# A change to a kernel

A Trainium2 kernel in raw Bass. Each change is traced through the code before it is run; then its result is given, and at the end why.

## The inputs

From the reference program:

~~~python
D_MODEL = 1024
BATCH = 1
SEQ = 256
DEPTH = 2
MEM_LEN = 256
XA_HEADS = 4
XA_HEAD_DIM = D_MODEL // XA_HEADS
D_FF = 256 * ((8 * D_MODEL // 3 + 255) // 256)
BRANCH_W = D_MODEL // 2
S5_GROUP = 16
S5_GROUPS = BRANCH_W // S5_GROUP
S5_STATE = 64
LRU_HEADS = 8
LRU_HEAD_DIM = BRANCH_W // LRU_HEADS
LRU_CONV = 4
LRU_C = 8.0
RW_HEAD_DIM = 64
RW_HEADS = BRANCH_W // RW_HEAD_DIM
RW_DECAY_RANK = 64
RW_A_RANK = 64
RW_GATE_RANK = 128
RW_COLS = 3 * BRANCH_W + RW_DECAY_RANK + RW_A_RANK + RW_GATE_RANK
N_BRANCH = 3
IN_COLS = BRANCH_W + 2 * BRANCH_W + RW_COLS + N_BRANCH * D_MODEL
IN_SPLITS = [BRANCH_W, 2 * BRANCH_W, 3 * BRANCH_W, 3 * BRANCH_W + RW_COLS]
RW_SPLITS = [BRANCH_W, 2 * BRANCH_W, 3 * BRANCH_W, 3 * BRANCH_W + RW_DECAY_RANK,
             3 * BRANCH_W + RW_DECAY_RANK + RW_A_RANK]
ALPHA = (2 * DEPTH) ** 0.25
BETA = (8 * DEPTH) ** -0.25
LN_EPS = 1e-5
RW_GN_EPS = 64e-5
kernel_name = "hybrid_s5_rglru_rwkv7_deepnorm_trunk"
~~~

The reference program's inputs, by name, type and shape:

~~~text
x: float32 [1, 256, 1024]
mem: float32 [1, 256, 1024]
ffn1_wg: float32 [2, 1024, 2816]
ffn1_wu: float32 [2, 1024, 2816]
ffn1_wd: float32 [2, 2816, 1024]
ln1_g: float32 [2, 1024]
ln1_b: float32 [2, 1024]
w_in: float32 [2, 1024, 6400]
s5_lam_re: float32 [2, 32, 64]
s5_lam_im: float32 [2, 32, 64]
s5_log_dt: float32 [2, 32]
s5_b_re: float32 [2, 32, 64, 16]
s5_b_im: float32 [2, 32, 64, 16]
s5_c_re: float32 [2, 32, 16, 64]
s5_c_im: float32 [2, 32, 16, 64]
s5_d: float32 [2, 512]
s5_glu_w1: float32 [2, 512, 1024]
s5_glu_w2: float32 [2, 512, 1024]
lru_conv_w: float32 [2, 4, 512]
lru_conv_b: float32 [2, 512]
lru_wa: float32 [2, 8, 64, 64]
lru_ba: float32 [2, 512]
lru_wx: float32 [2, 8, 64, 64]
lru_bx: float32 [2, 512]
lru_lambda: float32 [2, 512]
lru_w_out: float32 [2, 512, 1024]
rw_mu: float32 [2, 1792]
rw_w0: float32 [2, 512]
rw_w_up: float32 [2, 64, 512]
rw_a0: float32 [2, 512]
rw_a_up: float32 [2, 64, 512]
rw_g_up: float32 [2, 128, 512]
rw_k_k: float32 [2, 512]
rw_k_a: float32 [2, 512]
rw_r_k: float32 [2, 8, 64]
rw_ln_g: float32 [2, 512]
rw_ln_b: float32 [2, 512]
rw_w_out: float32 [2, 512, 1024]
mix_w_out: float32 [2, 1024, 1024]
ln2_g: float32 [2, 1024]
ln2_b: float32 [2, 1024]
xa_wq: float32 [2, 1024, 1024]
xa_wkv: float32 [2, 1024, 2048]
xa_wo: float32 [2, 1024, 1024]
ln3_g: float32 [2, 1024]
ln3_b: float32 [2, 1024]
ffn2_wg: float32 [2, 1024, 2816]
ffn2_wu: float32 [2, 1024, 2816]
ffn2_wd: float32 [2, 2816, 1024]
ln4_g: float32 [2, 1024]
ln4_b: float32 [2, 1024]
~~~

## The kernel

This version passes the check below. Parts that the changes do not touch are left out, as marked.

~~~python
from contextlib import ExitStack
import concourse.bass as bass
import numpy as np
from concourse import mybir
ALU = mybir.AluOpType
ACT = mybir.ActivationFunctionType
AX = mybir.AxisListType
F32 = mybir.dt.float32
F32R = mybir.dt.float32r
P = 128
D = 1024
T = 256
M = 256
L = 2
F = 2816
W = 512
NF = F // P
# ... lines 18 to 23 stand in the diff
NQ = NW * NC
XH = 4
RW0 = 3 * W
RWT = 14
# ... lines 28 to 37 left out
TWO_PI = 2.0 * np.pi
# ... lines 39 to 49 left out
def columns(rows, start=0):
    at, where = start, {}
# ... lines 52 to 78 left out
    return c
def ffn_items(i):
# ... lines 81 to 86 stand in the diff
            out.append((f"d{i}", j - 1))
    return out + [(f"d{i}", NF // 2 - 1)]
def plan():
    zs = [("z", j) for j in (0, 1, 6, 7, 8, 9, 10, 11, 12, 2, 3, 4, 5)]
    mid = [("gate", j) for j in range(4)] + [("w1", 0), ("w2", 0), ("w1", 1), ("w2", 1)]
# ... lines 92 to 102 stand in the diff
INDEX = {x: n for n, x in enumerate(PIECES)}
PLAIN = ("w1", "w2", "lru", "rw")
# ... lines 105 to 115 left out
ZORD = [x[1] for x in PLAN if x[0] == "z"]
def trunk(nc, io, consts, out):
    with ExitStack() as ctx:
# ... lines 119 to 129 left out
        def sem(name, n=None):
            s = nc.alloc_semaphore(name)
            per_layer[s.name] = n
            return s
        def at(s, n):
            return s, layer[0] * per_layer[s.name] + n
# ... lines 136 to 141 left out
        reg_a, a_at = sb("region_a", 6144)
        reg_r, r_at = sb("region_r", 8192)
        reg_z, _ = sb("region_z", 4 * T + RWT * (T + 1) + 4 * (T + 3) + 4 * T + 6)
        work, w_at = sb("work", 10240)
# ... lines 146 to 150 left out
        bT, _ = sb("s5_b", 2 * NW * P)
        cT, _ = sb("s5_c", 2 * NW * P)
        def view(region, at, *dims):
            n = 1
            for d in dims:
                n *= d
            v = region[:, at:at + n]
            if len(dims) == 1:
                return v
            names = "abcd"[:len(dims)]
            return v.rearrange(f"p ({' '.join(names)}) -> p {' '.join(names)}",
                               **{x: d for x, d in zip(names[1:], dims[1:])})
        def const(name):
            a, n = CCOL[name]
            return cst[:, a:a + n]
# ... lines 166 to 170 left out
        def pc(name, k=0, n=1):
            a = (PCOL_A if name in PCOL_A else PCOL_B)[name][0]
            return pcol[:, a + k:a + k + n]
# ... lines 174 to 177 left out
        merged = view(reg_a, 2048, ND, T)
        BK = view(reg_a, 4096, NW, NC, 2, C)
# ... lines 180 to 187 stand in the diff
        memT = [rounded("memT_hi", r_at, 0, ND, M), rounded("memT_lo", r_at, 2048, ND, M)]
# ... lines 189 to 194 stand in the diff
        lx = view(reg_z, LX_AT, NW, T + 3)
        ly = view(reg_z, LX_AT + NW * (T + 3), NW, T)
# ... lines 197 to 205 stand in the diff
        tmpB = view(reg_z, 3072, NQ, C)
        yT = view(reg_z, 1024, NW, T)
# ... lines 208 to 217 left out
        S0 = [view(reg_a, 5376 + 256 * i, NW, C) for i in range(2)]
        lnbc = view(work, 0, 2, D)
# ... lines 220 to 233 stand in the diff
        glu = view(work, 9216, NW, T)
        mtmp = view(reg_a, 4096, NW, T)
        col = {}
        used = [0]
        def small_cols(name, n):
            col[name] = small[:, used[0]:used[0] + n]
            used[0] += n
            return col[name]
# ... lines 242 to 244 left out
        nbias = [small_cols(f"nbias{t}", 1) for t in range(NT)]
        rstd = [small_cols(f"rstd{t}", 1) for t in range(NT)]
# ... lines 247 to 252 stand in the diff
        pC = small_cols("pC", NQ).rearrange("p (t c) -> p t c", t=NW)
        nmax, rsum, rinv = (small_cols(n, 2 * XH) for n in ("nmax", "rsum", "rinv"))
        assert used[0] <= 512
        banks = [ctx.enter_context(nc.psum_tensor(f"bank{b}", [P, 512], F32)) for b in range(8)]
        def bank(b, *dims):
            names = "abcd"[:len(dims)]
            if len(dims) <= 1:
                return banks[b][:, :]
            return banks[b][:, :].rearrange(f"p ({' '.join(names)}) -> p {' '.join(names)}",
                                            **{x: d for x, d in zip(names[1:], dims[1:])})
        def rota(kind, j, b=0):
            return ROTA_AT[((kind, j), b)] % 4
# ... lines 265 to 276 left out
        s_hh = sem("hidden_hi", NF)
        s_hl = sem("hidden_lo", NF)
# ... lines 279 to 289 left out
        s_silu = sem("silu_done", NF)
        s_h = sem("hidden_done", NF)
# ... lines 292 to 300 left out
        s_xTa = sem("xT_from_act", 8)
        s_xTd = sem("xT_from_dve", 8)
# ... lines 303 to 319 stand in the diff
        s_lg = sem("lru_gates_product", 2)
# ... lines 321 to 390 left out
        def released(item, b):
# ... lines 392 to 394 left out
            if kind in ("g1", "u1"):
# ... lines 396 to 403 stand in the diff
                return s_z, ZORD.index(j) + 1
            if kind == "gate":
# ... lines 406 to 441 left out
        def number(kind, j, m, l=None):
# ... lines 443 to 451 left out
        def split_index(kind, j, m=1, ahead=0, l=None, further=True):
# ... lines 453 to 463 left out
            def mark(self, ins, s):
                ins.then_inc(s, 1)
                self.n[s.name] = self.n.get(s.name, 0) + 1
                return self.n[s.name]
            def then(self, ins, s=None):
                s = s or self.chain
                self.eng.wait_ge(s, self.mark(ins, s))
        block = ctx.enter_context(nc.Block())
        @block.sync
        def _(sp):
# ... lines 474 to 512 left out
            def piece(l, n):
# ... lines 514 to 518 left out
                sp.dma_start(slot(raw, n % RAW, nk, cols), src).then_inc(s_w[n % RAW], 16)
            for l in range(L):
                params = parameters(l)
                if l == 0:
# ... lines 523 to 525 left out
                    for n in range(RAW, len(PIECES)):
                        piece(0, n)
                        for dst, src, s in params[4 * (n - RAW):4 * (n - RAW + 1)]:
                            sp.dma_start(dst, src).then_inc(s, 16)
                else:
                    for n in range(len(PIECES)):
                        piece(l, n)
                        for dst, src, s in params[4 * n:4 * n + 4]:
                            sp.dma_start(dst, src).then_inc(s, 16)
# ... lines 535 to 539 left out
        def _(pe):
            mm = nc.tensor.matmul
            def claim(kind, j, b=0):
                r = ROTA_AT[((kind, j), b)]
                if r >= 4:
                    pe.wait_ge(*at(*released(*ROTA[r - 4])))
                elif layer[0]:
                    s, v = released(*max((x for x in ROTA if ROTA_AT[x] % 4 == r), key=ROTA_AT.get))
                    pe.wait_ge(*at(s, v - per_layer[s.name]))
                return banks[r % 4]
# ... lines 550 to 629 left out
            def ffn(i):
                for kind, j in ffn_items(i):
                    if kind[0] in "gu":
                        if kind[0] == "g" and j == 0 and (i or layer[0]):
# ... lines 634 to 639 stand in the diff
                        pe.wait_ge(*at(s_dtx, 1))
# ... lines 641 to 643 left out
                    else:
                        if j == 0 and (i or layer[0]):
                            pe.wait_ge(*at(s_lny, 3 * NT * i))
                        pe.wait_ge(*at(s_hl, i * (NF // 2) + j + 1))
                        by_token(kind, j, hT, j == 0, j == NF // 2 - 1)
            def ln_turn(n, between=None):
                def turn(t, d):
                    return nc.tensor.transpose(banks[4 + d // 2][:, (d % 2) * T + t * P:(d % 2) * T + (t + 1) * P],
                                               xtok[:, t, d * P:(d + 1) * P], ident)
                pe.wait_ge(*at(s_lny, NT * n + NT))
                pe.wait_ge(*at(s_lnxa, NT * n + 1))
                for d in range(ND):
                    last = turn(0, d)
                last.then_inc(s_lnT, 1)
                if between:
                    between()
                pe.wait_ge(*at(s_lnx, n + 1))
                for b in (2, 3, 0, 1):
                    if b == 0:
# ... lines 663 to 675 stand in the diff
                    last = nc.tensor.transpose(banks[d // 2][:, (d % 2) * T + t * P:(d % 2) * T + (t + 1) * P],
                                               xtok[:, t, d * P:(d + 1) * P], ident)
            last.then_inc(s_preT, 1)
            pe.wait_ge(s_preX, 2)
# ... lines 680 to 730 stand in the diff
                pe.wait_ge(*at(s_y5d, NW))
                pe.wait_ge(*at(s_sq, 1))
                for h in range(2):
# ... lines 734 to 740 stand in the diff
                        pe.wait_ge(*at(s_nrm, 1))
# ... lines 742 to 919 left out
                by_channel("k", 0, memT, lambda b: pe.wait_ge(*at(s_memTl, b + 1)))
# ... lines 921 to 952 left out
                            last = nc.tensor.transpose(banks[rota("attn", h)][:, m * T + t * P:m * T + (t + 1) * P],
                                                       attn_p[:, h, t, m * P:(m + 1) * P], ident)
# ... lines 955 to 994 left out
        def _(act):
            st = Steps(act, c_act)
            def f(o, i, func, **kw):
                return nc.scalar.activation(o, i, func, **kw)
# ... lines 999 to 1022 left out
            def silu(i, j):
                hi_to(f"u{i}", j, 0)
                done_chunk(act, f"g{i}", j)
                if layer[0] or i * (NF // 2) + j >= 2:
                    act.wait_ge(*at(s_h, i * (NF // 2) + j - 1))
                st.mark(f(sil[j % 2], banks[rota(f"g{i}", j)][:, :], ACT.Silu), s_silu)
            def hidden_hi(i, j):
                hi_to(f"u{i}", j, 1, ahead=2)
                act.wait_ge(*at(s_h, i * (NF // 2) + j + 1))
                if j >= HELD:
                    done_chunk(act, f"d{i}", j - HELD)
                at_j = held("d", j)
# ... lines 1035 to 1041 stand in the diff
                st.mark(f(cosT[:, sl, :], rot[1], ACT.Sin, scale=-float(np.pi), bias=HALF_PI), s_rots)
            act.wait_ge(s_preT, 1)
# ... lines 1044 to 1047 left out
            f(xT[0][:, 0:4, :], xf[:, 0:4, :], ACT.Copy).then_inc(s_preA, 1)
            for l in range(L):
                layer[0] = l
                def prep1():
                    act.wait_ge(*at(s_pcol, 1))
                    st.mark(f(dt_, pc("log_dt", 0, NS), ACT.Exp), s_p2)
                    act.wait_ge(*at(s_p1, 1))
                    st.mark(f(u_, alam, ACT.Exp, scale=-1.0), s_p2)
                def prep2():
                    act.wait_ge(*at(s_p1, 2))
                    st.mark(f(rho, xr, ACT.Exp), s_p2)
                    st.mark(f(th, xr, ACT.Tanh, scale=0.5), s_p2)
                def prep3():
# ... lines 1061 to 1074 stand in the diff
                    for g in steps.get(j, ()):
# ... lines 1076 to 1082 stand in the diff
                    if n == 1:
                        act.wait_ge(*at(s_yrw, 1))
                    for k, x in enumerate("gb"):
                        act.dma_start(lnbc[:, k, :], io[f"ln{n + 1}_{x}"][l].unsqueeze(0).to_broadcast([P, D]))\
                            .then_inc(s_lnw, 16)
# ... lines 1088 to 1108 stand in the diff
                def gate_evac(j):
                    done_chunk(act, "gate", j)
# ... lines 1111 to 1139 left out
                for t in range(NW):
                    act.wait_ge(*at(s_y5d, t + 1))
# ... lines 1142 to 1162 left out
                def glu_sigmoid(j):
                    done_chunk(act, "w2", j)
                    for b in range(2):
                        if j:
                            act.wait_ge(*at(s_m, b + 1))
                        else:
                            act.wait_ge(*at(s_bon, 1))
# ... lines 1170 to 1176 stand in the diff
                for b in range(2):
                    st.mark(f(SV[C:P, :, 2 * b:2 * b + 2, :], bank(4 + b, 4, 2, C)[C:P], ACT.Copy), s_toke)
# ... lines 1179 to 1258 left out
                def softmax_exp(h):
                    act.wait_ge(*at(s_mx, h + 1))
                    for t in range(NT):
                        k = NT * h + t
                        ins = f(attn_p[:, h, t, :], banks[rota("attn", h)][:, t * M:(t + 1) * M], ACT.Exp, bias=nmax[:, k:k + 1],
                                scale=1.0 / 16.0, accum_out=rsum[:, k:k + 1])
# ... lines 1265 to 1320 left out
        def _(dve):
            st = Steps(dve, c_dve)
            v = nc.vector
            tt, ts, stt = v.tensor_tensor, v.tensor_scalar, v.scalar_tensor_tensor
            lo_at = [0]
            def lo_to(kind, j, m=1, ahead=0, l=None, further=True):
                while lo_at[0] <= split_index(kind, j, m, ahead, l, further):
                    i = lo_at[0]
                    if LO_AT[SPLITS[i]][0] == "dve":
                        dve.wait_ge(s_hi, i + 1)
                        n = SPLITS[i]
                        st.mark(tt(lo_flat(n), raw_flat(n), hi_flat(i), ALU.subtract), s_lo["dve"])
                    lo_at[0] += 1
            def ln(n, kind, j, scale, after, within=(), between=()):
# ... lines 1335 to 1371 left out
                for b in range(2, 4):
                    sl = slice(2 * b, 2 * b + 2)
                    st.then(affine(xf, b))
                    st.mark(tt(xT[1][:, sl, :], xf[:, sl, :], xT[0][:, sl, :], ALU.subtract), s_xTd)
            def hidden(i, j):
                lo_to(f"u{i}", j, 1, 1)
                dve.wait_ge(*at(s_silu, i * (NF // 2) + j + 1))
                if layer[0] or i * (NF // 2) + j >= 2:
                    dve.wait_ge(*at(s_hl, i * (NF // 2) + j - 1))
# ... lines 1381 to 1389 left out
            tt(xT[1][:, 4:8, :], xf[:, 4:8, :], xT[0][:, 4:8, :], ALU.subtract).then_inc(s_preX, 1)
# ... lines 1391 to 1397 left out
            def prep_a():
# ... lines 1399 to 1403 left out
                st.then(ts(rnd, rnd, MAGIC, None, ALU.subtract))
# ... lines 1405 to 1411 stand in the diff
                st.then(v.reciprocal(w_, w_))
# ... lines 1413 to 1424 left out
            def prep_b():
# ... lines 1426 to 1431 left out
                st.then(stt(nre, t1, -2.0, t2, ALU.mult, ALU.add))
# ... lines 1433 to 1438 stand in the diff
                st.then(v.reciprocal(den, den))
# ... lines 1440 to 1443 left out
                st.then(tt(fr, t1, den, ALU.mult))
# ... lines 1445 to 1455 stand in the diff
                st.then(ts(rot[1], rot[1], MAGIC, None, ALU.subtract))
                st.then(tt(rot[0], rot[0], rot[1], ALU.subtract), s_rot)
# ... lines 1458 to 1464 stand in the diff
                st.then(stt(rot[2], sinT[:, sl, :], -2.0, sinT[:, sl, :], ALU.mult, ALU.mult))
                st.then(stt(sinT[:, sl, :], sinT[:, sl, :], 2.0, cosT[:, sl, :], ALU.mult, ALU.mult), s_rot)
                st.then(ts(cosT[:, sl, :], rot[2], 1.0, None, ALU.add), s_rot)
            for l in range(L):
                layer[0] = l
                for j in range(NF // 2):
                    lo_to("g0", j, 0)
                    if j == 2:
# ... lines 1473 to 1514 stand in the diff
                    for t in range(n):
# ... lines 1516 to 1527 left out
                dve.wait_ge(*at(s_z, 9))
# ... lines 1529 to 1534 stand in the diff
                shift(6, 2)
# ... lines 1536 to 1580 left out
                dve.wait_ge(*at(s_y5d, NW))
# ... lines 1582 to 1601 left out
                def merge(k):
                    j, b = (k % 4) // 2, k % 2
                    sl = slice(2 * (k % 4), 2 * (k % 4) + 2)
# ... lines 1605 to 1616 left out
                    st.then(tt(merged[:, sl, :], merged[:, sl, :], tmp, ALU.add), s_m)
# ... lines 1618 to 1624 stand in the diff
                for b in range(2, 4):
                    st.mark(v.tensor_copy(SV[C:P, :, 2 * b:2 * b + 2, :], bank(4 + b, 4, 2, C)[C:P]), s_tokv)
                G4 = G.rearrange("p (q h) s -> p q h s", h=2)
                for g in range(4):
                    dve.wait_ge(*at(s_G, g + 1))
                    for par in range(2):
                        st.mark(tt(G4[:, 4 * g:4 * g + 4, par, :], bank(4 + 2 * (g % 2) + par, 4, P),
                                   const("maskG").unsqueeze(1).to_broadcast([P, 4, P]), ALU.mult), s_Ge)
# ... lines 1633 to 1639 stand in the diff
                        src = bank(4 + 2 * par + hf, 8, C)[r]
# ... lines 1641 to 1648 left out
                for b in range(2):
                    sl = slice(8 * b, 8 * b + 8)
# ... lines 1651 to 1658 left out
                for i in range(5):
                    for b in range(2):
                        dve.wait_ge(*at(s_WY, 2 * i + b + 1))
                        m = const(f"off{2 << i}").unsqueeze(1).to_broadcast([P, 8, C])
                        sl = slice(8 * b, 8 * b + 8)
# ... lines 1664 to 1672 left out
                for c in range(NC):
# ... lines 1674 to 1677 left out
                    if c < NC - 1:
                        dve.wait_ge(*at(s_Sn, c + 1))
                        pcb = pC[:, :, c:c + 1].to_broadcast([P, NW, C])
                        src, new = bank(7, 2, NW, C)[:, 0], S0[(c + 1) % 2]
# ... lines 1682 to 1693 left out
                for b in range(4):
                    dve.wait_ge(*at(s_memTe, b + 1))
                    sl = slice(2 * b, 2 * b + 2)
# ... lines 1697 to 1710 left out
                def merged_lo(j):
                    dve.wait_ge(*at(s_mh, j + 1))
                    sl = slice(2 * j, 2 * j + 2)
# ... lines 1714 to 1732 left out
                    st.then(v.tensor_reduce(nmax[:, k], bank(rota("attn", h), NT, M), AX.X, ALU.max))
# ... lines 1734 to 1742 left out
                def o_evac(h):
                    dve.wait_ge(*at(s_o, h + 1))
                    dve.wait_ge(*at(s_oh, h + 1))
                    sl = slice(2 * h, 2 * h + 2)
# ... lines 1747 to 1777 left out
        def _(pool):
            st = Steps(pool, c_pool)
            g = nc.gpsimd
            tt = g.tensor_tensor
            g.memset(wgate[:, :], 0.0).then_inc(s_zero, 1)
            def ln(n, first=None):
                final = n == 3 and layer[0] == L - 1
                if first:
# ... lines 1786 to 1796 left out
                for b in range(2):
                    pool.wait_ge(*at(s_xTa, 2 * n + b + 1))
                    sl = slice(2 * b, 2 * b + 2)
# ... lines 1800 to 1812 left out
            def hidden_lo(i, j):
                pool.wait_ge(*at(s_hh, i * (NF // 2) + j + 1))
                at_j = held("d", j)
                hi, lo = (x[:, at_j:at_j + 2, :].rearrange("p a t -> p (a t)") for x in hT)
                st.mark(tt(lo, htmp[j % 2], hi, ALU.subtract), s_hl)
            pool.wait_ge(s_preA, 2)
            tt(xT[1][:, 0:4, :], xf[:, 0:4, :], xT[0][:, 0:4, :], ALU.subtract).then_inc(s_preX, 1)
            pool.wait_ge(s_preX, 2)
            piece_lo("g0", 0, 0, 0)
            for l in range(L):
# ... lines 1823 to 1826 left out
                g.tensor_copy(prow[r0:r0 + NS, 0, :].rearrange("s (g q) -> s g q", g=2),
                              dt_raw[r0:r0 + NS, :].unsqueeze(2).to_broadcast([NS, 2, 64])).then_inc(s_dtx, 1)
                pool.wait_ge(*at(s_dtx, 1))
# ... lines 1830 to 1872 stand in the diff
                pool.wait_ge(*at(s_ops, 1))
# ... lines 1874 to 1877 left out
                for i in range(6):
# ... lines 1879 to 1881 left out
                    for b in range(2):
                        sl = slice(8 * b, 8 * b + 8)
# ... lines 1884 to 1924 left out
~~~

## The check

Each version is built for the chip and then run in the instruction-level simulator with its race detector on. The run must end, and the outputs must be finite and agree with the reference within bounds. A version can fail by a data race, a semaphore race, a deadlock, NaN or inf, wrong values, a read of memory that it has not written, or a refusal by the build. The simulator fills memory that was never written with NaN and refuses most reads of bytes that still belong to an earlier tile.

## Change 1, to the kernel above

~~~diff
--- before.py
+++ after.py
@@ -18,6 +18,7 @@
 ND = D // P
 NW = W // P
 NT = T // P
+H = T // 2
 NS = 16
 C = 64
 NC = T // C
@@ -81,6 +82,8 @@
     out = []
     for j in range(NF // 2):
         out += [(f"g{i}", j), (f"u{i}", j)]
+        if i == 0 and j == 8:
+            out.append(("cT", 0))
         if i == 0 and j == 1:
             out.append(("rowsT", 0))
         if j >= 1:
@@ -92,11 +95,11 @@
     mid += [("gate", j) for j in range(4, 8)] + [("lru", 0), ("lru", 1)] + [("gate", j) for j in range(8, 12)]
     mid += [("memT", 0)] + [("k", j) for j in range(4)] + [("v", 0), ("rw", 0), ("rw", 1), ("v", 1)]
     mid += [("mix", j) for j in range(4)] + [("v", 2), ("v", 3)]
-    out = ffn_items(0) + [("bcT", 0)] + zs + mid + [("q", j) for j in range(4)] + [("attn", h) for h in range(XH)]
+    out = ffn_items(0) + [("bT", 0), zs[0], ("k0", 0)] + zs[1:] + mid + [("q", j) for j in range(4)] + [("attn", h) for h in range(XH)]
     return out + [("wo", j) for j in range(4)] + ffn_items(1)
-BANKS_OF = {"rowsT": 1, "memT": 4, "bcT": 4, "g0": 1, "u0": 1, "g1": 1, "u1": 1, "z": 1, "gate": 1, "w1": 2, "w2": 2,
+BANKS_OF = {"rowsT": 1, "memT": 4, "cT": 2, "bT": 4, "k0": 1, "g0": 1, "u0": 1, "g1": 1, "u1": 1, "z": 1, "gate": 1, "w1": 2, "w2": 2,
             "lru": 2, "rw": 2, "k": 1, "v": 1, "q": 1, "attn": 1}
-NOT_WEIGHTS = ("attn", "rowsT", "bcT", "memT")
+NOT_WEIGHTS = ("attn", "rowsT", "cT", "bT", "k0", "memT")
 PLAN = plan()
 FFN_KINDS = "gud"
 PIECES = [(kind, j, m) for kind, j in PLAN if kind not in NOT_WEIGHTS for m in range(2)]
@@ -180,8 +183,12 @@
         attn_p = view(reg_a, 0, XH, NT, M)
         attn_pT = view(reg_a, 2048, XH, 2, T)
         oT = [rounded("oT_hi", a_at, 4096, ND, T), rounded("oT_lo", w_at, 8192, ND, T)]
-        cosT = view(reg_r, 0, NS, T)
-        sinT = view(reg_r, 4096, NS, T)
+        cosT = view(reg_r, 0, NS, H)
+        sinT = view(reg_r, 2048, NS, H)
+        bT1 = reg_r[:, 4096:5120]
+        cT1 = reg_r[:, 5120:6144]
+        cN = [view(reg_r, 6144 + 512 * i, NW, P) for i in range(2)]
+        k0T = view(reg_r, 7168, NW, 32)
         G = view(reg_r, 0, NQ * 2, P)
         BKtok = view(reg_r, 4096, NQ, P)
         SV = view(reg_r, 6144, NC, 8, C)
@@ -189,6 +196,7 @@
         kmT = view(reg_r, 4096, ND, M)
         vm = view(reg_r, 6144, 2, D)
         zu = view(reg_z, 0, NW, T)
+        zu2 = view(reg_z, 0, NW, H, 2)
         zrw = view(reg_z, 1024, RWT, T + 1)
         V_AT = 1024 + 8 * (T + 1)
         LX_AT = 1024 + RWT * (T + 1)
@@ -197,9 +205,9 @@
         memtok = view(reg_z, LX_AT, 2, D)
         b_raw = [view(reg_z, 256 * i, NS, 16) for i in range(2)]
         c_raw = [view(reg_z, 512 + 256 * i, NW, C) for i in range(2)]
-        b_bd = [view(reg_z, 1024 + 512 * i, NW, P) for i in range(2)]
+        b_bd = [view(reg_a, 2048 + 512 * i, NW, P) for i in range(4)]
         c_bd = [view(reg_z, 2048 + 512 * i, NW, P) for i in range(2)]
-        rot = [view(reg_z, 3072 + 1024 * i, 4, T) for i in range(3)]
+        rot = [view(reg_z, 3072 + 1024 * i, NS // 2, H) for i in range(3)]
         prow = view(reg_z, 6144, 2, P)
         Wst = view(reg_z, 1024, NQ, C)
         Ysb = view(reg_z, 2048, NQ, C)
@@ -220,14 +228,14 @@
         sil = [view(work, 4096 + 512 * i, 512) for i in range(2)]
         htmp = [view(work, 5120 + 512 * i, 512) for i in range(2)]
         bt_tmp = [view(work, 8192 + 256 * i, NS, 16) for i in range(2)]
+        c_tmp = [view(work, 8704 + 512 * i, NS, 32) for i in range(2)]
         xf = view(work, 6144, ND, T)
         qT = view(work, 4096, ND, T)
         merged_r = [rounded("merged_hi", w_at, 5120, ND, T), rounded("merged_lo", w_at, 7168, ND, T)]
-        s5m = view(work, 0, 2, 2, T)
-        s5v = view(work, 1024, 2, T)
-        s5z = [view(work, 1536 + 512 * i, 2, T) for i in range(2)]
-        s5n = view(work, 2560, 2, 2, T)
-        s5s = [view(work, 3584 + 512 * i, 2, T) for i in range(2)]
+        s5m = view(work, 0, 2, 2, 2, H)
+        s5w = view(work, 1024, 2, 2, H)
+        s5z = view(work, 1536, 2, 2, H)
+        s5n = [[view(work, (2048, 6144)[i] + 1024 * b, 2, 2, 2, H) for b in range(2)] for i in range(2)]
         kk = view(work, 3072, NW, T)
         kk_sq = view(work, 0, NW, T)
         kk_norm = view(work, 1024, NW, T)
@@ -247,6 +255,7 @@
         dt_, xr, rho, th, em, den = (small_cols(n, NS) for n in ("dt", "xr", "rho", "th", "em", "den"))
         ang, rnd, phi, s1, c1, aab = (small_cols(n, NS) for n in ("ang", "rnd", "phi", "s1", "c1", "aab"))
         nre, nim, fr, fi, t1, t2 = (small_cols(n, NS) for n in ("nre", "nim", "fr", "fi", "t1", "t2"))
+        lbr, rho2, fr1, fi1 = (small_cols(n, NS) for n in ("lbr", "rho2", "fr1", "fi1"))
         dt_raw = small_cols("dt_raw", 2)
         u_, w_, w2_, pl = (small_cols(n, NW) for n in ("u", "w", "w2", "pl"))
         sp8, sp8n, omka, alam = (small_cols(n, NW) for n in ("sp8", "sp8n", "omka", "alam"))
@@ -303,17 +312,18 @@
         s_xg = sem("x_tok_gain_applied", 16)
         s_p1 = sem("prep_dve", 4)
         s_p2 = sem("prep_act", 6)
-        s_p3 = sem("prep_pool", 5)
-        s_bcT = sem("bc_turned", 4)
-        s_bce = sem("bc_evac_act", 4)
-        s_rot = sem("rotation_dve", 16)
-        s_rots = sem("rotation_act", 8)
+        s_p3 = sem("prep_pool", 7)
+        s_bcT = sem("bc_turned", 6)
+        s_bce = sem("bc_evac_act", 7)
+        s_rot = sem("rotation_dve", 8)
+        s_rots = sem("rotation_act", 4)
         s_z = sem("z_evacuated", 13)
-        s_bu = sem("s5_bu", 16)
-        s_fwd = sem("s5_rotated", 16)
-        s_scan = sem("s5_scanned", 16)
-        s_back = sem("s5_rotated_back", 16)
-        s_y5 = sem("s5_y", 16)
+        s_k0 = sem("s5_k0_product", 1)
+        s_c1 = sem("s5_c_next", 2)
+        s_bu = sem("s5_bu", 8)
+        s_fwd = sem("s5_rotated", 8)
+        s_back = sem("s5_rotated_back", 8)
+        s_y5 = sem("s5_y", 4)
         s_y5d = sem("s5_y_plus_du", 4)
         s_ys5 = sem("s5_gelu", 4)
         s_conv = sem("lru_conv", 4)
@@ -396,8 +406,12 @@
                 return s_h, NF // 2 + j + 1
             if kind == "rowsT":
                 return s_pcol, 1
-            if kind == "bcT":
-                return (s_bce, b + 1)
+            if kind == "cT":
+                return s_bce, b + 1
+            if kind == "bT":
+                return s_bce, 2 + b + 1
+            if kind == "k0":
+                return s_bce, 7
             if kind == "memT":
                 return s_memTl, b + 1
             if kind == "z":
@@ -634,6 +648,8 @@
                             first_chunk(kind, j, 2 if i else -1)
                         else:
                             by_channel(kind, j, xT)
+                    elif kind == "cT":
+                        turn_bc("cT", (0, 1))
                     elif kind == "rowsT":
                         o = claim("rowsT", 0)
                         pe.wait_ge(*at(s_par, 16 * N_PAR_DMA))
@@ -663,13 +679,22 @@
                         pe.wait_ge(*at(s_lnxa, NT * n + 2))
                     turn(1, 2 * b)
                     turn(1, 2 * b + 1).then_inc(s_lnT, 1)
-            def turn_bc(bs):
+            def turn_bc(kind, bs):
                 for b in bs:
-                    o, src = claim("bcT", 0, b), (b_bd + c_bd)[b]
-                    pe.wait_ge(*at(s_p3, b + 1))
+                    o, src = claim(kind, 0, b), (c_bd if kind == "cT" else b_bd)[b]
+                    pe.wait_ge(*at(s_p3, b + 1 + (2 if kind == "bT" else 0)))
                     for t in range(NW):
                         last = nc.tensor.transpose(o[:, t * P:(t + 1) * P], src[:, t, :], ident)
                     last.then_inc(s_bcT, 1)
+            def s5_k0():
+                o = claim("k0", 0)
+                for t in range(NW):
+                    for i in range(2):
+                        for q in range(4):
+                            c = slice(32 * q, 32 * q + 32)
+                            last = mm(o[c, 32 * t:32 * t + 32], b_bd[i][:, t, c], view(cT, 512 * i, NW, P)[:, t, c],
+                                      start=(t == 0 and i == 0), stop=(i == 1), skip_group_check=True)
+                last.then_inc(s_k0, 1)
             pe.wait_ge(s_pre, 32)
             for t in range(NT):
                 for d in range(ND):
@@ -680,51 +705,72 @@
             for l in range(L):
                 layer[0] = l
                 ffn(0)
-                turn_bc((0, 1))
-                ln_turn(0, lambda: turn_bc((2, 3)))
+                turn_bc("bT", (0, 1))
+                ln_turn(0, lambda: turn_bc("bT", (2, 3)))
                 zq = list(ZORD)
                 def z_chunk():
                     if len(zq) == len(ZORD):
                         first_chunk("z", zq.pop(0), 0)
                     else:
                         by_channel("z", zq.pop(0), xT)
-                def s5_in(s):
-                    t, q = s // 4, s % 4
-                    if s == 0:
+                def s5_in(t):
+                    if t == 0:
                         pe.wait_ge(*at(s_z, 2))
-                        pe.wait_ge(*at(s_bce, 4))
+                        pe.wait_ge(*at(s_bce, 6))
                         pe.wait_ge(*at(s_lny, 2))
-                    if s >= 2:
-                        pe.wait_ge(*at(s_fwd, s - 1))
-                    o = bank(4 + s % 2, 2, T)
-                    for i in range(2):
-                        last = mm(o[:, i, :], view(bT, 512 * i, NW, P)[32 * q:32 * q + 32, t, :],
-                                  zu[32 * q:32 * q + 32, t, :], start=True, stop=True)
-                    last.then_inc(s_bu, 1)
-                def s5_out(s):
-                    t, q = s // 4, s % 4
-                    if q == 0 and t >= 2:
+                    else:
+                        pe.wait_ge(*at(s_fwd, 2 * t))
+                    for h in range(2):
+                        for i in range(2):
+                            for j, w in enumerate((bT1, bT)):
+                                for b in range(2):
+                                    r = slice(32 * (2 * h + b), 32 * (2 * h + b) + 32)
+                                    last = mm(bank(4 + b, 2, 2, H)[:, h, i, :], view(w, 512 * i, NW, P)[r, t, :],
+                                              zu2[r, t, :, j], start=(h == 0 and i == 0 and j == 0), stop=(j == 1),
+                                              skip_group_check=True)
+                                    if h == 1 and i == 1 and j == 1:
+                                        last.then_inc(s_bu, 1)
+                def s5_out(t):
+                    if t == 0:
+                        pe.wait_ge(*at(s_bce, 7))
+                        pe.wait_ge(*at(s_c1, 2))
+                    if t >= 2:
                         pe.wait_ge(*at(s_y5d, t - 1))
-                    pe.wait_ge(*at(s_back, s + 1))
-                    o = banks[6 + t % 2][32 * q:32 * q + 32, 0:T]
-                    for i in range(2):
-                        last = mm(o, view(cT, 512 * i, NW, P)[:, t, 32 * q:32 * q + 32], s5s[s % 2][:, i, :],
-                                  start=(i == 0), stop=(i == 1))
+                    pe.wait_ge(*at(s_back, 2 * t + 2))
+                    o = bank(6 + t % 2, 2, 2, H)[:, 0]
+                    def term(j, at_k, n, w, c, i, stop=False):
+                        for q in range(4):
+                            r = slice(32 * q, 32 * q + 32)
+                            last = mm(o[r, j, at_k:at_k + n], w[:, t, r], s5n[t % 2][q % 2][:, c, q // 2, i, 0:n],
+                                      start=False, stop=stop, skip_group_check=True)
+                        return last
+                    for q in range(4):
+                        r = slice(32 * q, 32 * q + 32)
+                        mm(o[r, 0, :], k0T[r, t, :], zu2[r, t, :, 0], start=True, stop=False, skip_group_check=True)
+                    for j in range(2):
+                        at_k, n = (1, H - 1) if j == 0 else (0, H)
+                        cr, ci = (view((cT1, cT)[j], 512 * i, NW, P) for i in range(2))
+                        term(j, at_k, n, cr, 0, 0)
+                        term(j, at_k, n, cN[1 - j], 1, 1)
+                        term(j, at_k, n, ci, 1, 0)
+                        last = term(j, at_k, n, ci, 0, 1, True)
                     last.then_inc(s_y5, 1)
                 z_chunk()
+                s5_k0()
                 z_chunk()
                 s5_in(0)
-                s5_in(1)
-                for s in range(NS):
-                    if s % 2 == 0:
+                for step in (("in", 1), None, ("out", 0), ("in", 2), None, ("out", 1), ("in", 3), None, ("out", 2), None):
+                    if step is None or step[0] == "in" and step[1] == 1:
                         z_chunk()
-                    if s >= 1:
-                        s5_out(s - 1)
-                    if s + 2 < NS:
-                        s5_in(s + 2)
+                    if step is None:
+                        z_chunk()
+                    elif step[0] == "in":
+                        s5_in(step[1])
+                    else:
+                        s5_out(step[1])
                 while zq:
                     z_chunk()
-                s5_out(NS - 1)
+                s5_out(NW - 1)
                 def gate(j):
                     by_channel("gate", j, xT)
                 gate(0)
@@ -734,7 +780,7 @@
                     last = mm(banks[6 + h][:, :], const("heads"), kk_sq[:, 2 * h:2 * h + 2, :], start=True, stop=True)
                 last.then_inc(s_ss, 1)
                 pe.wait_ge(*at(s_conv, NW))
-                pe.wait_ge(*at(s_fwd, NS))
+                pe.wait_ge(*at(s_fwd, 8))
                 for g in range(2):
                     if g == 1:
                         half_chunk("gate", 1, 0, xT)
@@ -1035,7 +1081,7 @@
                 st.mark(f(hT[0][:, at_j:at_j + 2, :].rearrange("p a t -> p (a t)"), htmp[j % 2], ACT.Copy), s_hh)
             def rotation(q, *piece):
                 act.wait_ge(*at(s_rot, 4 * q + 1))
-                sl = slice(4 * q, 4 * q + 4)
+                sl = slice(8 * q, 8 * q + 8)
                 st.mark(f(sinT[:, sl, :], rot[0], ACT.Sin, scale=float(np.pi)), s_rots)
                 hi_to(*piece)
                 act.wait_ge(*at(s_rot, 4 * q + 2))
@@ -1061,14 +1107,19 @@
                     act.wait_ge(*at(s_p1, 3))
                     st.mark(f(s1, ang, ACT.Sin, scale=0.5), s_p2)
                     st.mark(f(c1, aab, ACT.Sin, scale=-0.5, bias=HALF_PI), s_p2)
-                def prep_evac(bs):
+                def prep_evac(kind, bs):
                     for b in bs:
-                        dst = view(bT if b < 2 else cT, 512 * (b % 2), 512)
-                        act.wait_ge(*at(s_bcT, b + 1))
-                        ins = f(dst, banks[rota("bcT", 0, b)][:, :], ACT.Copy, scale=-1.0 if b == 3 else 1.0)
+                        o = banks[rota(kind, 0, b)][:, :]
+                        act.wait_ge(*at(s_bcT, b + 1 + (2 if kind == "bT" else 0)))
+                        if kind == "bT":
+                            ins = f(view(bT if b < 2 else bT1, 512 * (b % 2), 512), o, ACT.Copy)
+                        else:
+                            ins = f(view(cT, 512 * b, 512), o, ACT.Copy, scale=-1.0 if b else 1.0)
+                            if b == 0:
+                                ins = f(cN[0].rearrange("p t c -> p (t c)"), o, ACT.Copy, scale=-1.0)
                         st.mark(ins, s_bce)
                 steps = {2: [prep1], 4: [prep2, prep3], 5: [lambda: rotation(0, "u0", 5, 0)],
-                         7: [lambda: rotation(1, "u0", 7, 0)], 9: [lambda: rotation(2, "u0", 9, 0)]}
+                         7: [lambda: rotation(1, "u0", 7, 0)], 9: [lambda: prep_evac("cT", (0, 1))]}
                 for j in range(NF // 2):
                     if j in steps:
                         hi_to("g0", j)
@@ -1076,7 +1127,6 @@
                         g()
                     silu(0, j)
                     hidden_hi(0, j)
-                rotation(3, "d0", NF // 2 - 1, 0)
                 def ln_weights(n):
                     if n or layer[0]:
                         act.wait_ge(*at(s_xg, 2 * NT * n))
@@ -1088,21 +1138,24 @@
                 ln_weights(0)
                 hi_to("z", ZORD[0], 0, further=False)
                 normalise(0, 0)
-                prep_evac((0, 1))
+                prep_evac("bT", (0, 1))
                 hi_to("z", ZORD[0], further=False)
                 normalise(0, 1)
                 ln(0)
-                prep_evac((2, 3))
+                prep_evac("bT", (2, 3))
                 dst = {0: zu[:, 0:2, :], 1: zu[:, 2:4, :], 2: lx[:, 0:2, 3:], 3: lx[:, 2:4, 3:],
                        4: ly[:, 0:2, :], 5: ly[:, 2:4, :]}
                 dst.update({6 + k: zrw[:, 2 * k:2 * k + 2, 1:] for k in range(7)})
-                act.wait_ge(*at(s_bce, 4))
-                act.wait_ge(*at(s_rot, 16))
+                act.wait_ge(*at(s_bce, 6))
+                act.wait_ge(*at(s_rot, 8))
                 for j in ZORD:
                     hi_to("z", j, ahead=1)
                     done_chunk(act, "z", j)
                     func = ACT.Gelu_apprx_tanh if j in (4, 5) else ACT.Copy
                     st.mark(f(dst[j], bank(rota("z", j), 2, T), func), s_z)
+                    if j == ZORD[0]:
+                        act.wait_ge(*at(s_k0, 1))
+                        st.mark(f(k0T.rearrange("p t c -> p (t c)"), banks[rota("k0", 0)][:, 0:P], ACT.Copy), s_bce)
                 hi_to("gate", 0)
                 act.wait_ge(*at(s_kk, 1))
                 st.mark(f(kk_sq, kk, ACT.Square), s_sq)
@@ -1170,7 +1223,7 @@
                         st.mark(f(glu[:, 2 * b:2 * b + 2, :], bank(rota("w2", j, b), 2, T), ACT.Sigmoid), s_glu)
                 glu_sigmoid(0)
                 act.wait_ge(*at(s_tok, 1))
-                act.wait_ge(*at(s_back, NS))
+                act.wait_ge(*at(s_back, 8))
                 for b in range(2):
                     st.mark(f(BKtok[:, 4 * b:4 * b + 4, :], bank(4 + b, 4, P), ACT.Copy), s_toke)
                 act.wait_ge(*at(s_tok, 2))
@@ -1405,7 +1458,7 @@
                 for part in (PI_A, PI_B, PI_C):
                     st.then(stt(ang, rnd, -part, ang, ALU.mult, ALU.add))
                 st.then(stt(aab, ang, -1.0, ang, ALU.mult, ALU.max), s_p1)
-                st.then(ts(phi, ang, 1.0 / TWO_PI, None, ALU.mult))
+                st.then(ts(phi, ang, 2.0 / TWO_PI, None, ALU.mult))
                 lo_to("g0", 3)
                 dve.wait_ge(*at(s_p2, 2))
                 st.then(ts(w_, u_, 2.0, None, ALU.add))
@@ -1433,6 +1486,8 @@
                 st.then(stt(t1, s1, 2.0, c1, ALU.mult, ALU.mult))
                 lo_to("u0", 5)
                 st.then(tt(nim, rho, t1, ALU.mult))
+                st.then(ts(lbr, nre, 1.0, None, ALU.add))
+                st.then(tt(rho2, rho, rho, ALU.mult))
                 st.then(tt(t1, lre, lre, ALU.mult))
                 st.then(tt(t2, lim, lim, ALU.mult))
                 st.then(tt(den, t1, t2, ALU.add))
@@ -1445,11 +1500,17 @@
                 st.then(tt(t1, nim, lre, ALU.mult))
                 st.then(tt(t2, nre, lim, ALU.mult))
                 st.then(tt(t1, t1, t2, ALU.subtract))
-                st.then(tt(fi, t1, den, ALU.mult), s_p1)
+                st.then(tt(fi, t1, den, ALU.mult))
+                st.then(tt(t1, fr, lbr, ALU.mult))
+                st.then(tt(t2, fi, nim, ALU.mult))
+                st.then(tt(fr1, t1, t2, ALU.subtract))
+                st.then(tt(t1, fr, nim, ALU.mult))
+                st.then(tt(t2, fi, lbr, ALU.mult))
+                st.then(tt(fi1, t1, t2, ALU.add), s_p1)
             def rotation_angle(q):
-                j, sl = 2 * q + 4, slice(4 * q, 4 * q + 4)
-                time = const("time").unsqueeze(1).to_broadcast([P, 4, T])
-                turns = phi[:, sl].unsqueeze(2).to_broadcast([P, 4, T])
+                j, sl = 2 * q + 4, slice(8 * q, 8 * q + 8)
+                time = const("time")[:, 0:H].unsqueeze(1).to_broadcast([P, 8, H])
+                turns = phi[:, sl].unsqueeze(2).to_broadcast([P, 8, H])
                 st.then(tt(rot[0], time, turns, ALU.mult))
                 st.then(ts(rot[1], rot[0], MAGIC, None, ALU.add))
                 lo_to("g0", j)
@@ -1458,7 +1519,7 @@
                 lo_to("u0", j, 0)
                 st.then(stt(rot[1], rot[0], -1.0, rot[0], ALU.mult, ALU.max), s_rot)
             def rotation_combine(q, before, within):
-                sl = slice(4 * q, 4 * q + 4)
+                sl = slice(8 * q, 8 * q + 8)
                 lo_to(*before)
                 lo_to(*within)
                 dve.wait_ge(*at(s_rots, 2 * q + 2))
@@ -1473,42 +1534,48 @@
                         prep()
                     if j == 3:
                         prep_a()
-                    if j in (4, 6, 8, 10):
+                    if j in (4, 6):
                         rotation_angle((j - 4) // 2)
-                    if j in (5, 7, 9):
+                    if j in (5, 7):
                         rotation_combine((j - 5) // 2, ("g0", j), ("u0", j, 0))
                     if j == 5:
                         prep_b()
                     hidden(0, j)
-                rotation_combine(3, ("d0", NF // 2 - 2), ("d0", NF // 2 - 1, 0))
                 lo_to("d0", NF // 2 - 1, further=False)
                 ln(0, "d0", NF // 2 - 1, 0.5 / ALPHA, [("z", ZORD[0])])
-                def s5_forward(s):
-                    dve.wait_ge(*at(s_bu, s + 1))
-                    src = bank(4 + s % 2, 2, T)
-                    cs = cosT[:, s:s + 1, :].to_broadcast([P, 2, T])
-                    sn = sinT[:, s:s + 1, :].to_broadcast([P, 2, T])
-                    tt(s5m[:, 0, :, :], src, cs, ALU.mult)
-                    st.then(tt(s5m[:, 1, :, :], src, sn, ALU.mult), s_fwd)
-                    tt(s5v[:, 0, :], s5m[:, 0, 0, :], s5m[:, 1, 1, :], ALU.add)
-                    st.then(tt(s5v[:, 1, :], s5m[:, 0, 1, :], s5m[:, 1, 0, :], ALU.subtract))
-                    if s >= 2:
-                        dve.wait_ge(*at(s_back, s - 1))
-                    for i in range(2):
-                        ins = v.tensor_tensor_scan(s5z[s % 2][:, i, :], rho[:, s:s + 1].to_broadcast([P, T]),
-                                                   s5v[:, i, :], 0.0, ALU.mult, ALU.add)
-                    st.then(ins, s_scan)
+                def s5_half(t, b, piece):
+                    sl = slice(4 * t + b, 4 * t + b + 3, 2)
+                    cs, sn = (x[:, sl, :].unsqueeze(2).to_broadcast([P, 2, 2, H]) for x in (cosT, sinT))
+                    src = bank(4 + b, 2, 2, H)
+                    dve.wait_ge(*at(s_bu, 2 * t + b + 1))
+                    tt(s5m[:, 0], src, cs, ALU.mult)
+                    st.then(tt(s5m[:, 1], src, sn, ALU.mult), s_fwd)
+                    tt(s5w[:, :, 0, :], s5m[:, 0, :, 0, :], s5m[:, 1, :, 1, :], ALU.add)
+                    st.then(tt(s5w[:, :, 1, :], s5m[:, 0, :, 1, :], s5m[:, 1, :, 0, :], ALU.subtract))
+                    for h in range(2):
+                        s = 4 * t + b + 2 * h
+                        for i in range(2):
+                            ins = v.tensor_tensor_scan(s5z[:, h, i, :], rho2[:, s:s + 1].to_broadcast([P, H]),
+                                                       s5w[:, h, i, :], 0.0, ALU.mult, ALU.add)
+                    st.then(ins)
+                    lo_to(*piece)
+                    if t >= 2:
+                        dve.wait_ge(*at(s_y5, t - 1))
+                    n = s5n[t % 2][b]
+                    tt(n[:, 0], s5z, cs, ALU.mult)
+                    st.mark(tt(n[:, 1], s5z, sn, ALU.mult), s_back)
                 def s5_skip(t):
-                    dve.wait_ge(*at(s_y5, 4 * t + 4))
-                    st.then(stt(zu[:, t, :], zu[:, t, :], pc("s5_d", t), banks[6 + t % 2][:, 0:T], ALU.mult, ALU.add),
-                            s_y5d)
+                    dve.wait_ge(*at(s_y5, t + 1))
+                    u = zu2[:, t].rearrange("p k j -> p j k")
+                    st.then(stt(u, u, pc("s5_d", t), bank(6 + t % 2, 2, 2, H)[:, 0], ALU.mult, ALU.add), s_y5d)
                 lo_to("z", ZORD[1])
                 dve.wait_ge(*at(s_xg, 2 * NT))
-                for s in range(NS):
-                    lo_to("z", ZORD[2 + s // 2], s % 2)
-                    s5_forward(s)
-                    if s >= 6 and s % 4 == 2:
-                        s5_skip((s - 6) // 4)
+                for t in range(NW):
+                    for b in range(2):
+                        lo_to("z", ZORD[2 + 2 * t + b], 0)
+                        s5_half(t, b, ("z", ZORD[2 + 2 * t + b]))
+                    if t >= 2:
+                        s5_skip(t - 2)
                 def shift(a, n):
                     before = wk[6][:, 0:n, :]
                     st.then(tt(before, zrw[:, a:a + n, 0:T], zrw[:, a:a + n, 1:T + 1], ALU.subtract))
@@ -1529,6 +1596,7 @@
                 dve.wait_ge(*at(s_zz, 2))
                 lo_to("z", ZORD[10], 0)
                 shift(12, 2)
+                s5_skip(2)
                 lo_to("z", ZORD[10])
                 shift(4, 2)
                 lo_to("z", ZORD[11], 0)
@@ -1618,7 +1686,6 @@
                 merge(0)
                 merge(1)
                 dve.wait_ge(*at(s_tok, 1))
-                dve.wait_ge(*at(s_back, NS))
                 for b in range(2, 4):
                     st.mark(v.tensor_copy(BKtok[:, 4 * b:4 * b + 4, :], bank(4 + b, 4, P)), s_tokv)
                 dve.wait_ge(*at(s_tok, 2))
@@ -1633,7 +1700,7 @@
                 merge(2)
                 merge(3)
                 dve.wait_ge(*at(s_N, 1))
-                dve.wait_ge(*at(s_p3, 5))
+                dve.wait_ge(*at(s_p3, 7))
                 for par in range(2):
                     r = slice(C * par, C * par + C)
                     for hf in range(2):
@@ -1830,43 +1897,43 @@
                 for j in range(5):
                     hidden_lo(0, j)
                 pool.wait_ge(*at(s_raw, 16 * 13))
-                pool.wait_ge(*at(s_p1, 4))
                 half_s, half_c = const("half_state"), const("half_chan")
-                frb, fib = (x.unsqueeze(2).to_broadcast([P, NS, 16]) for x in (fr, fi))
-                for i in range(2):
-                    a, b = (frb, fib) if i == 0 else (fib, frb)
-                    st.then(tt(bt_tmp[0], b_raw[0], a, ALU.mult))
-                    st.then(tt(bt_tmp[1], b_raw[1], b, ALU.mult))
-                    st.then(tt(bt_tmp[0], bt_tmp[0], bt_tmp[1], ALU.subtract if i == 0 else ALU.add))
-                    for h in range(2):
-                        dst = b_bd[i].rearrange("p t (s h c) -> p (t s) h c", s=4, h=2)[:, :, h, :]
-                        ins = tt(dst, bt_tmp[0], half_s[:, h:h + 1].unsqueeze(2).to_broadcast([P, NS, 16]), ALU.mult)
-                    st.then(ins, s_p3)
-                    hidden_lo(0, 5 + i)
                 for i in range(2):
                     for h in range(2):
                         ins = tt(c_bd[i][:, :, 64 * h:64 * h + 64], c_raw[i],
                                  half_c[:, h:h + 1].unsqueeze(2).to_broadcast([P, NW, C]), ALU.mult)
                     st.then(ins, s_p3)
-                    hidden_lo(0, 7 + i)
-                for j in range(9, NF // 2):
-                    hidden_lo(0, j)
+                hidden_lo(0, 5)
+                pool.wait_ge(*at(s_p1, 4))
+                frb, fib, fr1b, fi1b = (x.unsqueeze(2).to_broadcast([P, NS, 16]) for x in (fr, fi, fr1, fi1))
+                for i in range(4):
+                    a, b = ((frb, fib), (fib, frb), (fr1b, fi1b), (fi1b, fr1b))[i]
+                    st.then(tt(bt_tmp[0], b_raw[0], a, ALU.mult))
+                    st.then(tt(bt_tmp[1], b_raw[1], b, ALU.mult))
+                    st.then(tt(bt_tmp[0], bt_tmp[0], bt_tmp[1], ALU.add if i % 2 else ALU.subtract))
+                    for h in range(2):
+                        dst = b_bd[i].rearrange("p t (s h c) -> p (t s) h c", s=4, h=2)[:, :, h, :]
+                        ins = tt(dst, bt_tmp[0], half_s[:, h:h + 1].unsqueeze(2).to_broadcast([P, NS, 16]), ALU.mult)
+                    st.then(ins, s_p3)
+                    hidden_lo(0, 6 + i)
+                pool.wait_ge(*at(s_bce, 2))
+                lr, li = (x.unsqueeze(2).to_broadcast([P, NS, 32]) for x in (lbr, nim))
+                cr, ci = (view(cT, 512 * i, NS, 32) for i in range(2))
+                o_re, o_im = (cT1[:, 512 * i:512 * i + 512].rearrange("p (s c) -> p s c", s=NS) for i in range(2))
+                o_neg = cN[1].rearrange("p t (q c) -> p (t q) c", q=4)
+                tt(c_tmp[0], cr, lr, ALU.mult)
+                st.then(tt(c_tmp[1], ci, li, ALU.mult))
+                st.then(tt(o_re, c_tmp[0], c_tmp[1], ALU.add))
+                st.then(g.tensor_scalar(o_neg, o_re, -1.0, None, ALU.mult), s_c1)
+                tt(c_tmp[0], ci, lr, ALU.mult)
+                st.then(tt(c_tmp[1], cr, li, ALU.mult))
+                st.then(tt(o_im, c_tmp[0], c_tmp[1], ALU.subtract), s_c1)
+                hidden_lo(0, 10)
                 ln(0, ("z", ZORD[0], 0))
-                pool.wait_ge(*at(s_bce, 4))
-                pool.wait_ge(*at(s_rot, 16))
+                pool.wait_ge(*at(s_bce, 6))
+                pool.wait_ge(*at(s_rot, 8))
                 st.then(g.memset(zrw[:, :, 0:1], 0.0), s_zz)
                 st.then(g.memset(lx[:, :, 0:3], 0.0), s_zz)
-                for s in range(NS):
-                    pool.wait_ge(*at(s_scan, s + 1))
-                    z = s5z[s % 2]
-                    cs = cosT[:, s:s + 1, :].to_broadcast([P, 2, T])
-                    sn = sinT[:, s:s + 1, :].to_broadcast([P, 2, T])
-                    tt(s5n[:, 0, :, :], z, cs, ALU.mult)
-                    st.then(tt(s5n[:, 1, :, :], z, sn, ALU.mult))
-                    if s >= 2:
-                        pool.wait_ge(*at(s_y5, s - 1))
-                    tt(s5s[s % 2][:, 0, :], s5n[:, 0, 0, :], s5n[:, 1, 1, :], ALU.subtract)
-                    st.then(tt(s5s[s % 2][:, 1, :], s5n[:, 0, 1, :], s5n[:, 1, 0, :], ALU.add), s_back)
                 for j in range(4):
                     for m in range(2):
                         gate_lo(j, m)
~~~

### Trace

1. Hunks in order.
- `H` = 128.
- Plan items `cT` (2 banks), `bT` (4) and `k0` (1) replace `bcT`.
- `reg_r`: `cosT`, `sinT` halved; new `bT1` 4096:5120, `cT1` 5120:6144, `cN` 6144:7168, `k0T` 7168:7296.
- `zu2`; `b_bd` becomes four views at `reg_a` 2048:4096; `rot` reshaped.
- `work`: `c_tmp` 8704:9728, `s5m` 0:1024, `s5w` 1024:1536, `s5z` 1536:2048, `s5n` 2048:4096 and 6144:8192.
- Four new `small_cols`; semaphore counts; `released`.
- PE: `turn_bc`, `s5_k0`, `s5_in`, `s5_out`, schedule.
- ACT: `rotation`, `prep_evac`, `k0T` copy.
- DVE: `phi` doubled, new factors, `s5_half`, `s5_skip`, one `s_back` wait removed.
- Pool: `c_bd` first, four `b_bd`, `cT1`/`cN[1]`; back-rotation removed.

2. Counts per layer. `s_p3`: 2 + 4 printed marks plus one left out (old 5 = 4 + 1) gives 7. `s_bcT` 2 + 4 = 6. `s_bce` 2 + 4 + 1 = 7. `s_rot`: 2 per angle, 2 per combine, q = 0, 1 gives 8. `s_rots` 4, `s_bu` 8, `s_fwd` 8, `s_back` 8, `s_y5` 4, `s_c1` 2. `s_y5d`: skips 0 and 1 in the loop, `s5_skip(2)` added; the old loop covered skips 0 to 2 (s = 6, 10, 14), so skip 3 lies in the omitted lines. The constants all agree.

3. Row tiles in `s5_in`. Partition group 2h + b writes bank 4 + b. For t = 0 the issue order is rows 0:32 to bank 4, 32:64 to bank 5, repeated over j and i; then h = 1 sends rows 64:96 to bank 4 and 96:128 to bank 5. Question: do two row tiles write one bank without a wait? Matmul 7 (rows 0:32, bank 4) and matmul 9 (rows 64:96, bank 4) are separated only by matmul 8, on bank 5, with no semaphore. All outputs span 128 partitions, so they share every quadrant. The Trainium skill, "PSUM — Partial Sum Buffer", states that different row tiles may not access one bank at the same time and that software must synchronise them. The Trainium skill, "TensorE: Matmul & The Clock Gate", states that matmuls of distinct row groups run concurrently, starting a few nanoseconds apart. The old code had the wait: bank 4 + s % 2 changed row tile only after `pe.wait_ge(*at(s_fwd, s - 1))`. That wait now stands only between values of t. A bank conflict follows at t = 0, layer 0.

4. Accumulation bits in `s5_in`. `start` is set only at h = i = j = 0, once for each b. Later column groups find clear bits and overwrite at j = 0, then add at j = 1. Columns are disjoint, so the sums are right apart from step 3. `s_bu` rises on the last matmul of each bank, matching the wait for `2 * t + b + 1`.

5. `s5_k0`. Operands span 128 rows; outputs go to quadrant q, columns 32t. `start` fires once per quadrant at t = 0, i = 0, so the bits behave. No wait but the one in `claim` precedes the reads. `b_bd[0..1]` is covered by the earlier PE wait on `s_p3` up to 6 in `turn_bc("bT")`. `cT` is written by ACT up to `s_bce` 2. With six four-bank-rotation entries between, `bT` b = 0 to 3, `z0`, `k0`, the claim for `k0` waits for `bT` b = 1, `s_bce` 4. The marks before that were issued by ACT after the `cT` copies, and pool's `s_bce` 2 wait also precedes `hidden_lo(0, 10)`, which the last `d0` item waits on through `s_hl`. That chain closes it.

6. Deadlock in `ffn(0)`. PE's `cT` at j = 8 needs `s_p3` 1 and 2, raised by pool after `hidden_lo(0, 4)`. ACT's `prep_evac("cT")` at j = 9 needs `s_bcT` 2. `hi_to("g0", 9)` runs before it. PE then issues d0 7, and g0 9 claims earlier banks; any claim on a `cT` bank waits for `s_bce` 1 or 2, which ACT reaches after `hidden_hi(0, 8)`. Pool's `s_p1` 4 comes from `prep_b` at j = 5, which needs only ACT's j = 4 steps. `hidden_lo(0, 10)` waits behind `s_bce` 2, reached at ACT j = 9. No cycle appears.

7. S5 loop progress. PE order: in0, z, in1, z, out0, in2, z, out1, in3, z, out2, z, remaining z, out3. `in(t)` needs `s_fwd` 2t; `out(t)` needs `s_back` 2t + 2; DVE t = 2 needs `s_y5` 1, given by out0 before in2. `out(2)` needs `s_y5d` 1 from `s5_skip(0)` after DVE t = 2; `out(3)` needs `s_y5d` 2 after DVE t = 3. z chunks: two before, five in the loop as ZORD[2..6], the rest afterwards. DVE's `lo_to` up to ZORD[9] waits on ACT's `hi_to`, one chunk ahead of evacuation: t = 3, b = 1 needs ZORD[8] roughly, issued after out2, which needs only t = 2. The buffer slot rules are left out.

8. DVE neighbours in `s5_half`. `s5m` is rewritten after the `s5w` chain wait; `s5w` after the scan's `st.then(ins)`. `s5z` is read by the final `st.mark(..., s_back)` without a wait, but the next scan follows two chain waits on later instructions of the same in-order queue. `s5n[t % 2]` is guarded by `s_y5` t − 1. `s5n[1]` overlays `xf`; `s_xg` and the z evacuations precede t = 1, and pool's `ln` reads of `xf` feed `xT[1]`, which the z chunks behind `s_z` 2 consume.

9. `s5_out`. The four `k0T` matmuls use diagonal tiles, row group q into quadrant q, so different row tiles write different quadrants of one bank. They are followed by 128-row matmuls into the same quadrants, a second place of the kind in step 3, less clear since the tiling modes differ. j = 0 column 0 comes from k0 alone; j = 1 columns overwrite on clear bits, then add. `cN[1 - j]` pairs −Re with `cT1` for j = 0 and with `cT` for j = 1, which gives Re(C·rot·z) correctly.

10. Overlays. `cN` and `cT1` lie over the previous layer's `kmT`/`vm`, long since read by PE before `ffn(1)`. `BKtok` writes by DVE lost the `s_back` wait, now DVE's own marks; PE's reads of `bT1`, `cT1` end before `s_tok`, and DVE has waited `s_y5`. `b_bd` at `reg_a` 2048:4096 is written during `ffn(0)`; the position of `hT` is left out. `c_tmp` 9216:9728 overlaps only `glu`, written later. `small` grows by 64 columns under `assert used[0] <= 512`; the total cannot be formed.

11. Weighing. Counts, bits and progress close. The unguarded change of row tile within bank 4 and bank 5 in `s5_in` occurs on every schedule, at t = 0 of layer 0, and the wait that separated such writes is gone. The alternation of banks keeps neighbours apart by one matmul only, which leaves some chance that the check tolerates it. The forecast is a PSUM bank conflict, reported as a data race.

Verdict before the run: it fails with a data race (chance of passing: 42 in 100).

### Result

The version failed with a data race.

~~~text
PsumBankConflict: PSUM bank conflict (core 0): PE WRITE(bank4) and the earlier PE WRITE(bank4) both use PSUM bank 4, partitions 0-31, and nothing orders them: the earlier instruction is PE instruction #1513 and engine PE is only synchronized with PE instructions through #1506. PSUM collision: two Tensor Engine matmuls from different row tiles (stationary operands at SBUF partitions 0 and 64, tiling mode 32x128) write the same PSUM bank quadrant (partitions 0-127 and 0-127) without ordering. The PE array runs different row tiles of one tiling mode concurrently; on trn2 this is NRT error 1004 (PSUM_COLLISION) at 4 or more fp32 columns per matmul and silently wrong sums at 1-2 columns.
Prior Instruction I-2755 :  PE Matmult out=[dt.float32@bank4_set+128:[[512, 128], [1, 128]]] in=[dt.float32@region_z_57_set+1:[[6688, 32], [2, 128]], dt.float32@s5_b_64_set+512:[[1024, 32], [1, 128]]] start_tensor_calc=False stop_tensor_calc=True tile_size=(32, 128) tile_position=(0, 0) 
Current Instruction I-2757 :  PE Matmult out=[dt.float32@bank4_set+256:[[512, 128], [1, 128]]] in=[dt.float32@region_z_57_set+428032:[[6688, 32], [2, 128]], dt.float32@region_r_56_set+528384:[[8192, 32], [1, 128]]] start_tensor_calc=False stop_tensor_calc=False tile_size=(32, 128) tile_position=(64, 0) 
~~~

## Trying a fix

Step 3 found it: I-2755 is bank 4's last h = 0 matmul (rows 0, column 128) and I-2757 its first h = 1 matmul (rows 64, column 256), with only bank 5's matmul between. A completion wait between the two values of h must restore order.

~~~diff
--- before.py
+++ after.py
@@ -321,5 +321,5 @@
         s_k0 = sem("s5_k0_product", 1)
         s_c1 = sem("s5_c_next", 2)
-        s_bu = sem("s5_bu", 8)
+        s_bu = sem("s5_bu", 16)
         s_fwd = sem("s5_rotated", 8)
         s_back = sem("s5_rotated_back", 8)
@@ -722,4 +722,6 @@
                         pe.wait_ge(*at(s_fwd, 2 * t))
                     for h in range(2):
+                        if h:
+                            pe.wait_ge(*at(s_bu, 4 * t + 2))
                         for i in range(2):
                             for j, w in enumerate((bT1, bT)):
@@ -729,5 +731,5 @@
                                               zu2[r, t, :, j], start=(h == 0 and i == 0 and j == 0), stop=(j == 1),
                                               skip_group_check=True)
-                                    if h == 1 and i == 1 and j == 1:
+                                    if i == 1 and j == 1:
                                         last.then_inc(s_bu, 1)
                 def s5_out(t):
@@ -1548,5 +1550,5 @@
                     cs, sn = (x[:, sl, :].unsqueeze(2).to_broadcast([P, 2, 2, H]) for x in (cosT, sinT))
                     src = bank(4 + b, 2, 2, H)
-                    dve.wait_ge(*at(s_bu, 2 * t + b + 1))
+                    dve.wait_ge(*at(s_bu, 4 * t + b + 3))
                     tt(s5m[:, 0], src, cs, ALU.mult)
                     st.then(tt(s5m[:, 1], src, sn, ALU.mult), s_fwd)
~~~

Each bank now signals after each row tile: four increments per t, 16 per layer. The wait for 4t + 2 completes both h = 0 tiles before h = 1 begins; the vector engine's 4t + b + 3 still means a full bank. The existing wait on s_fwd covers the change of t. Later code was never reached: k0T's diagonal matmuls before full-row terms, and overlays of s5n with left-out buffers, could still fail. Passing is somewhat likelier than not. Chance of passing: 68 in 100.

The patched version read memory that it had not written, or went out of bounds.

~~~text
RuntimeError: Attempt to read data for sbuf tensor region_r_56 (id: 13) accessed memory that's partially uninitialized
~~~

### A second try, on top of the first

The bank conflict is gone; the first try's cause held, and a fault it hid now shows: a read of region_r partly never written. The message names no instruction or columns. Before the change cosT and sinT, 4096 columns each, filled all 8192 columns of reg_r in layer 0. Now they end at 4096, bT1 and cT1 at 6144, cN at 7168, and k0T is 128 columns, ending at 7296. Columns 7296:8192 stay unwritten. SV lies over 6144:8192, and its printed copies fill only partitions C:P; likely a left-out read of its lower partitions meets that gap, where finite leftovers served before. Halving the tables set this off. The repair must define those columns once, before any later writer; the pool engine's opening memset, ahead of all its signals, is the place.

~~~diff
--- before.py
+++ after.py
@@ -1849,4 +1849,5 @@
             g = nc.gpsimd
             tt = g.tensor_tensor
+            g.memset(reg_r[:, 7296:8192], 0.0)
             g.memset(wgate[:, :], 0.0).then_inc(s_zero, 1)
             def ln(n, first=None):
~~~

The memset completes the cover of reg_r: 0:7296 is written by the tables and factors, 7296:8192 by zeros. It precedes every signal of the pool engine, so writers and readers that follow s_p3 are ordered after it, and no count changes. Values there were irrelevant before, since the parent passed with table leftovers. The risk is that the unnamed read is another one, or that a left-out overlay of s5n fails next. Passing is likelier than not. Chance of passing: 70 in 100.

The patched version passed the check.

The run confirms both repairs together, in the simulator only; the patched version was not run on a chip. The wait orders the row tiles within each bank and gives up overlap between the h = 0 and h = 1 matmuls. The memset gives the last 896 columns of `reg_r` defined values, so it cures an unwritten read there. That `SV` was the reader stays a guess at left-out lines.

## Why change 1 failed

The Trainium skill, "PSUM — Partial Sum Buffer", decides the first fault: different row tiles of one tiling mode must not write one bank quadrant at once, and software must order them. Before the change, the row tile of a bank changed only after `pe.wait_ge(*at(s_fwd, s - 1))`. On a chip an overlap at this width raises an error (not run).

The second fault has its own rule: memory must be written before it is read, and the simulator fills unwritten memory with NaN. The larger tables had met that rule unasked.

The trace in hindsight. The forecast was right, and step 3 decided it with the right pair, the seventh and ninth matmuls.

Step 10 weighs what the new views overwrite, but not which columns of `reg_r` lost their only early writer; the second fault lay there.

Step 7 miscounts: "five in the loop as ZORD[2..6]". The loop issues nine chunks, one before in1 and two at each of the four `None` entries, ZORD[2..10], so ZORD[8] is issued before out2, not "after out2".

Step 9's second suspect, the `k0T` matmuls followed by 128-row terms, is unchanged in the patched version; the check accepts it, which settles nothing about the chip. Step 11's doubt about tolerance is settled.

Step 6 says that `prep_b` needs only ACT's j = 4 steps, but at j = 5 DVE runs `rotation_combine(0, ...)` first, which waits for `s_rots` 2 from ACT's `rotation(0, "u0", 5, 0)`. The DVE values that this rotation waits for come from `rotation_angle(0)` at j = 4, so still no cycle appears in the printed lines.

Step 10 also says that `c_tmp` 9216:9728 overlaps only `glu`, but `oT_lo`, at 8192:10240 of `work`, covers it too; its readers stand in left-out lines, and neither message points there. Steps 2, 7 and 10 rested on left-out lines.

To carry over. When a change packs matmuls from several row tiles, list the bank and quadrants each row tile writes; two row tiles of one tiling mode that would write the same bank quadrant need separate banks or quadrants, or a wait or an explicit drain between the writes, since PE queue order does not keep them apart. When it shrinks a buffer, also list the columns that lose their writer.
